# A change to a kernel

A Trainium2 kernel in Tile. Each change is traced through the code before it is run; then its result is given, and at the end why.

## The inputs

From the reference program:

~~~python
D_MODEL = 1024
BATCH = 1
SEQ = 256
DEPTH = 2
HEAD_DIM = 64
GROUP_W = D_MODEL // 4
MIX_W = 4 * GROUP_W
DIFF_HEADS = GROUP_W // HEAD_DIM
DIFF_QK_DIM = HEAD_DIM // 2
CONV_W = GROUP_W
CONV_KERNEL = 31
GMLP_HEADS = GROUP_W // HEAD_DIM
GMLP_W = GROUP_W
CHUNK = 128
FOX_HEADS = GROUP_W // HEAD_DIM
FOX_W = GROUP_W
D_FF = ((8 * D_MODEL // 3 + 127) // 128) * 128
Q_BLOCK = 128
N_MOD = 9
EPS = 1e-6
NEG_INF = -1e30
DIFF_Q0 = 0
DIFF_K0 = DIFF_Q0 + DIFF_HEADS * 2 * DIFF_QK_DIM
DIFF_V0 = DIFF_K0 + DIFF_HEADS * 2 * DIFF_QK_DIM
CONV0 = DIFF_V0 + DIFF_HEADS * HEAD_DIM
GMLP0 = CONV0 + 2 * CONV_W
FOX_Q0 = GMLP0 + 2 * GMLP_W
FOX_K0 = FOX_Q0 + FOX_W
FOX_V0 = FOX_K0 + FOX_W
FOX_F0 = FOX_V0 + FOX_W
IN_COLS = FOX_F0 + FOX_HEADS
HG_HEADS = 4
HG_DK = 128
HG_DV = 128
HG_WIDTH = HG_HEADS * HG_DK
HG_CHUNK = 64
AT_HEADS = 8
AT_KV_HEADS = 2
AT_HEAD_DIM = 64
AT_WIDTH = AT_HEADS * AT_HEAD_DIM
AT_KV_WIDTH = AT_KV_HEADS * AT_HEAD_DIM
WINDOW = 128
ATT_BLOCK = 128
def setup_inputs(seed=0):
    out = dict(first_inputs(seed))
    for name, value in second_inputs(seed + 1).items():
        if name != "x":
            out[name + "_2"] = value
    return out
def setup_inputs(seed=0):
    import zlib
    import numpy as np
    out = dict(_drawn_inputs(seed))
    spreads = {}
    factors = {'diff_qk_g': 5.321,
     'diff_out_g': 3.071,
     'conv_b': 4.621,
     'conv_norm_g': 3.65,
     'conv_norm_b': 8.0,
     'gmlp_norm_g': 7.01,
     'gmlp_norm_b': 8.0,
     'fox_qk_g': 8.0}
    for name, (base, spread) in spreads.items():
        noise = np.random.default_rng([zlib.crc32(name.encode()), seed]).standard_normal(out[name].shape)
        drawn = base * np.exp(spread * noise) if base else spread * noise
        out[name] = __import__('jax').numpy.asarray(drawn.astype(out[name].dtype))
    for name, factor in factors.items():
        out[name] = (out[name] * factor).astype(out[name].dtype)
    return out
~~~

## The kernel

This version passes the check below. Parts that the changes do not touch are left out, as marked.

~~~python
import math
from contextlib import ExitStack, contextmanager
import numpy as np
import concourse.bass as bass
import concourse.tile as tile
from concourse import mybir
from concourse._compat import with_exitstack
F32 = mybir.dt.float32
F32R = mybir.dt.float32r
BF16 = mybir.dt.bfloat16
U8 = mybir.dt.uint8
AF = mybir.ActivationFunctionType
ALU = mybir.AluOpType
AX = mybir.AxisListType
PSUM = bass.MemoryType.PSUM
S, D, DEPTH, DFF = 256, 1024, 2, 2816
NFF = DFF // 256
EPS = 1e-6
NEG = -1e30
TAPS = 31
FIRST = 3
AHEAD = 3
TAIL = 4
CONV_STEP = 2
BOOST = 30
PACEM = 3.0
NA = 2
TAIL1 = 3
NORM_WAIT = 5
PACE0 = 30.0
PACE1 = 31.0
NS2 = 62
NS1 = 5
NR = 3
Z1_COLS = {
    "conv": [(768, 1280)],
    "dqk": [(0, 512)],
    "vv": [(512, 768), (2304, 2560)],
    "fqk": [(1792, 2304)],
    "gmlp": [(1280, 1792)],
}
Z1_ORDER = ("conv", "dqk", "fqk", "vv", "gmlp")
Z1 = [(n, Z1_COLS[n]) for n in Z1_ORDER]
OUT1 = [0, 3, 2, 1]
MIX1 = ("diff", "conv", "gmlp", "fox")
_PERM = [(2048 + 64 * h, 2112 + 64 * h) for i in range(4) for h in (i, i + 4)]
Z2 = [
    ("hq", [(0, 512)]),
    ("hg", [(1536, 2048)]),
    ("hf", [(512, 1024)]),
    ("hi", [(1024, 1536)]),
    ("aq", _PERM),
    ("akv", [(2560, 2816)]),
    ("ga0", [(2816, 3328)]),
    ("ga1", [(3328, 3840)]),
    ("gb0", [(3840, 4352)]),
    ("gb1", [(4352, 4864)]),
]
LEV_A, LEV_B = (64, 32, 16, 8), (4, 2, 1)
def weight_plan():
    plan = []
    def cols(key, name, l, ranges):
        for i in range(2):
            plan.append((key + (i,), ("c", name, l, ranges, i)))
    def rows(key, name, l, i):
        plan.append((key + (i,), ("r", name, l, None, i)))
    for l in range(DEPTH):
        for f in (1, 2):
            def ranges(c):
                return [(256 * c, 256 * c + 256), (DFF + 256 * c, DFF + 256 * c + 256)]
            first = FIRST if (l, f) == (0, 1) else 0
            for i in range(2):
                for c in range(first):
                    plan.append((("b1", l, f"ffn{f}", c, i), ("c", f"ffn{f}_w_in", l, ranges(c), i)))
            for c in range(first, NFF):
                cols(("b1", l, f"ffn{f}", c), f"ffn{f}_w_in", l, ranges(c))
            for i in range(NFF):
                rows(("b1", l, f"ffn{f}o"), f"ffn{f}_w_out", l, i)
            if f == 1:
                for name, rng in Z1:
                    cols(("b1", l, name), "w_in", l, rng)
                for i in OUT1:
                    rows(("b1", l, "out"), "w_out", l, i)
    for l in range(DEPTH):
        for f in (1, 2):
            for c in range(NFF):
                for i in range(2):
                    plan.append((("b2", l, f"ffn{f}", c, i), ("g", f, l, c, i)))
            for i in range(NFF):
                rows(("b2", l, f"ffn{f}o"), f"w_ffn{f}_down_2", l, i)
            if f == 1:
                for name, ranges in Z2:
                    if name == "akv":
                        plan.append((("b2", l, name), ("k", "w_in_2", l, ranges, 0)))
                    else:
                        cols(("b2", l, name), "w_in_2", l, ranges)
                for i in range(2):
                    rows(("b2", l, "bh"), "w_branch_hgrn_2", l, i)
                for i in range(2):
                    plan.append((("b2", l, "ba", i), ("p", "w_branch_attn_2", l, None, i)))
                for i in range(4):
                    rows(("b2", l, "out"), "w_out_2", l, i)
    return plan
def phase_of(key):
    base = 6 * (key[0] == "b2") + 3 * key[1]
    return base + (0 if key[2].startswith("ffn1") else 2 if key[2].startswith("ffn2") else 1)
def pack_weights(inputs):
    out = []
    for _, (kind, name, l, ranges, i) in weight_plan():
# ... lines 110 to 114 left out
        elif kind in "ck":
            k = slice(512 * i, 512 * i + 512) if kind == "c" else slice(0, D)
            sub = np.concatenate([inputs[name][l, k, a:b] for a, b in ranges], axis=1)
        elif kind == "p":
            w = inputs[name][l]
            sub = np.concatenate([w[64 * h:64 * h + 64] for j in range(2) for h in (2 * i + j, 2 * i + j + 4)], axis=0)
        else:
            sub = inputs[name][l, 256 * i:256 * i + 256]
        n = sub.shape[0] // 128
        out.append(sub.reshape(2, n // 2, 128, -1).transpose(0, 2, 1, 3).reshape(2, 128, 1024))
    return np.stack(out)
_F1 = {}
# ... lines 127 to 131 left out
NCOL = sum(n for _, n in _F1.values())
def pack_cols(inp):
    out = np.zeros((128, NCOL), np.float32)
    def put(name, a):
        o, n = _F1[name]
        out[:a.shape[0], o:o + n] = a.reshape(a.shape[0], n)
    def fm(a):
        return a.reshape(-1, 128).T
    def rep(a, k):
        return np.concatenate([a] * k, axis=-1)
# ... lines 142 to 163 left out
def pack(inp):
# ... lines 165 to 172 left out
    def level(b):
        j, t = np.arange(128)[:, None], np.arange(128)[None, :]
        mid = t // (2 * b) * 2 * b + b
        return np.where(t >= mid, (j >= mid) & (j <= t), (j > t) & (j < mid)).astype(np.float32)
    s_, t_ = np.arange(128)[:, None], np.arange(128)[None, :]
    def pair(b):
        return (s_ // (2 * b) == t_ // (2 * b)) & (s_ % (2 * b) < b) & (t_ % (2 * b) >= b)
    d["lev"] = np.concatenate([level(b) for b in LEV_A] + [(s_ <= t_).astype(np.float32)] + [level(b) for b in LEV_B]
                              + [(s_ > t_).astype(np.float32)], 1)
    d["pred"] = np.concatenate([pair(16) | pair(32) | pair(64)] + [pair(b) for b in (8, 4, 2, 1)] + [s_ == t_],
                               1).astype(np.float32)
    dist = (np.arange(128)[:, None] + 128) - np.arange(256)[None, :]
    d["sbias"] = np.concatenate(
        [np.where((dist >= 0) & (dist < 128), np.float32(-(2.0 ** -(h + 1))) * dist.astype(np.float32), np.float32(NEG))
         for i in range(4) for h in (i, i + 4)], 1).astype(ml_dtypes.bfloat16)
    d["gains"] = inp["norm_gains_2"]
    d["lbs"] = inp["hgrn_lower_bounds_2"].reshape(1, 1024)
    q = np.arange(128)
    m = np.where(q[None, :] > q[:, None], np.float32(NEG), np.float32(0))
    z = np.zeros_like(m)
    d["bmask"] = np.concatenate([np.eye(128, dtype=np.float32), m, m, m, m, z, m, z, m], 1).astype(ml_dtypes.bfloat16)
    return {k: np.ascontiguousarray(v) for k, v in d.items()}
INS = ["ws", "cols", "x", "c", "adaw", "wf", "gmn", "wst", "bmask", "lev", "pred", "sbias", "gains", "lbs"]
@with_exitstack
def body(ctx, tc, ws, cols, x, c, adaw, wf, gmn, wst, bmask, lev, pred, sbias, gains, lbs, out, phases=range(12)):
    nc = tc.nc
    V, A, T = nc.vector, nc.scalar, nc.tensor
    phases = list(phases)
    order = [k for k, _ in weight_plan()]
    plan = {k: i for i, k in enumerate(order)}
    uid = [0]
    def nm(p):
        uid[0] += 1
        return f"{p}{uid[0]}"
    def pool(name, bufs=1, stack=ctx, **kw):
        return stack.enter_context(tc.tile_pool(name=name, bufs=bufs, **kw))
    const = pool("const")
    wr_p = pool("wr", NR)
    s2_p = pool("s2", NS2)
    s1_p = pool("s1", NS1)
    sm_p = pool("sm", 24)
    row_p = pool("row", 2)
    ps_p = pool("ps", 8, space=PSUM)
    def s2(shape=(128, 512), dt=F32):
        return s2_p.tile(list(shape), dt, tag="s2", name=nm("s"))
    def s1(shape=(128, 256), dt=F32):
        return s1_p.tile(list(shape), dt, tag="s1", name=nm("h"))
    def sm(n):
        return sm_p.tile([128, 32], F32, tag="sm", name=nm("m"))[:, 0:n]
    def tp(shape, dt=F32):
        return ps_p.tile(list(shape), dt, tag="ps", name=nm("t"))
    def accum():
        return ps_p.tile([128, 512], F32, tag="ps", name=nm("a"))
    def row_tile():
        return row_p.tile([128, D], F32, tag="row", name=nm("row"))
    h = const.tile([128, 2, D], F32, name="h")
    col_sb = const.tile([128, NCOL], F32, name="col_sb")
    def C(name, i=0, n=None):
        o, w = _F1[name]
        return col_sb[:, o + i:o + (w if n is None else i + n)]
    ident = C("ident")
    identb = const.tile([128, 128], BF16, name="identb")
    xh = const.tile([128, 8, S], F32R, name="xh")
    xl = const.tile([128, 8, S], F32R, name="xl")
    epsc = const.tile([128, 2], F32, name="epsc")
    V.memset(epsc[:, 0:1], EPS)
    V.memset(epsc[:, 1:2], 4.0 * EPS)
    @contextmanager
    def sooner(n):
        p0 = tc.cur_priority
        tc.cur_priority = p0 - n
        yield
        tc.cur_priority += n
    threads = []
    def advance(g):
        try:
            next(g)
        except StopIteration:
            threads.remove(g)
    def spawn(g):
        threads.append(g)
        advance(g)
    def pump():
        for g in list(threads):
            advance(g)
    def until(cond):
        while not cond():
            pump()
    jobs = []
    pace = [0.0, 0.0]
    def step():
        pace[1] += pace[0]
        for _ in range(min(int(pace[1]), len(jobs))):
            jobs.pop(0)()
        pace[1] -= int(pace[1])
    def split(dst_h, dst_l, src):
        A.copy(dst_h, src)
        V.tensor_tensor(out=dst_l, in0=src, in1=dst_h.bitcast(F32), op=ALU.subtract)
    loaded = {}
    nxt = [min((plan[k] for k in plan if phase_of(k) in phases), default=0)]
    end = 1 + max((plan[k] for k in plan if phase_of(k) in phases), default=0)
    def load_next():
        res = []
        for i in range(2):
            raw = wr_p.tile([128, 1024], F32, tag="wr", name=nm("wr"))
            nc.sync.dma_start(out=raw, in_=ws[nxt[0], i])
            for j in range(2):
                hi, lo = s2(dt=F32R), s2(dt=F32R)
                split(hi, lo, raw[:, 512 * j:512 * j + 512])
                res.append((hi, lo))
        loaded[order[nxt[0]]] = res
        nxt[0] += 1
    def weights(key):
        while nxt[0] <= min(plan[key] + AHEAD, end - 1):
            load_next()
        step()
        return loaded.pop(key)
    def mm3(acc, a, b, wh, wl, start, stop):
        T.matmul(acc, a, wh, start=start, stop=False)
        T.matmul(acc, a, wl, start=False, stop=False)
        T.matmul(acc, b, wh, start=False, stop=stop)
    def mm_cols(acc, w, k, t):
        hi, lo = w[k // 4][k % 4]
        ts = slice(128 * t, 128 * t + 128)
        mm3(acc[t], xh[:, k, ts], xl[:, k, ts], hi, lo, k == 0, k == 7)
    def gemm_cols(key):
        acc = [accum(), accum()]
        w = [None, None]
        for k in range(8):
            if k % 4 == 0:
                w[k // 4] = weights(key + (k // 4,))
            for t in range(2):
                mm_cols(acc, w, k, t)
            if k % 2:
                pump()
        return acc
    def gemm_pair(key0, key1):
        acc = [[accum(), accum()] for _ in range(2)]
        w = {}
        for t in range(2):
            until(lambda: t in normed)
            for n, key in enumerate((key0, key1)):
                if t == 0:
                    w[n] = [weights(key + (i,)) for i in range(2)]
                for k in range(8):
                    mm_cols(acc[n], w[n], k, t)
                    if k % 2:
                        pump()
        normed.clear()
        return acc
    def gemm_rows(keys, src, tail, fin, ready=None):
        acc = [[accum(), accum()] for _ in range(2)]
        n = len(keys)
        held = []
        def run(w, i, ts_):
            gh, gl = src(i)
            for j in range(2):
                for t in ts_:
                    t_ = slice(128 * t, 128 * t + 128)
                    for m in range(2):
                        hi, lo = w[2 * j + m]
                        mm3(acc[t][m], gh[:, j, t_], gl[:, j, t_], hi, lo, i == 0 and j == 0, i == n - 1 and j == 1)
                pump()
        for i, key in enumerate(keys):
            w = weights(key)
            if i < n - tail:
                run(w, i, (0, 1))
            else:
                run(w, i, (0,))
                held.append((w, i))
        fin(0, acc[0])
        if ready is not None:
            until(ready)
        for w, i in held:
            run(w, i, (1,))
        fin(1, acc[1])
    def rsqrt(dst, src, scale, eps=0):
        n = src.shape[1]
        v, a = sm(n), sm(n)
        A.activation(a, src, AF.Ln, scale=scale, bias=epsc[:, eps:eps + 1])
        A.activation(a, a, AF.Exp, scale=-0.5)
        V.tensor_scalar(out=v, in0=src, scalar1=scale, scalar2=(1.0, 4.0)[eps] * EPS, op0=ALU.mult, op1=ALU.add)
        V.tensor_tensor(out=v, in0=v, in1=a, op=ALU.mult)
        V.scalar_tensor_tensor(out=v, in0=v, scalar=-0.5, in1=a, op0=ALU.mult, op1=ALU.mult)
        V.scalar_tensor_tensor(out=dst, in0=v, scalar=1.5, in1=a, op0=ALU.add, op1=ALU.mult)
    def tables(name):
        tc.keep_in_program_order(A.preload_act_table_set(name))
    def ln_exp():
        tables("natural_log_exp_and_others")
    def row_rstd(halves, half=False, boost=0):
        ss = sm(2)
        for i, src in enumerate(halves):
            junk = s1([128, 512], BF16)
            A.activation(junk, src, AF.Square, accum_out=ss[:, i:i + 1])
        r = sm(1)
        with sooner(boost):
            V.tensor_tensor(out=r, in0=ss[:, 0:1], in1=ss[:, 1:2], op=ALU.add)
            rsqrt(r, r, (4.0 if half else 1.0) / D, 1 if half else 0)
        return r
    def hh(t, q):
        return h[:, t, 512 * q:512 * q + 512]
    def transposed(src):
        ps = tp([128, 4, 128])
        for j in range(4):
            T.transpose(ps[:, j], src[:, 128 * j:128 * j + 128], ident)
        return ps
    rows = {}
    normed = set()
    def deferred(ph):
        return ph >= 6 and ph % 3 != 1
    def norm_a(ph, t):
        res = []
        if deferred(ph):
            for q in range(2):
                xs = s2()
                V.tensor_tensor(out=xs, in0=hh(t, q), in1=rows["pre", ph][:, 512 * q:512 * q + 512], op=ALU.mult)
                res.append(xs)
            rows["r", ph, t] = row_rstd([hh(t, 0), hh(t, 1)])
            return res
        r = row_rstd([hh(t, 0), hh(t, 1)])
        for q in range(2):
            xs = s2()
            if ph < 6:
                V.tensor_scalar(out=xs, in0=hh(t, q), scalar1=r, scalar2=None, op0=ALU.mult)
            else:
                V.scalar_tensor_tensor(out=xs, in0=hh(t, q), scalar=r, in1=rows["pre", ph][:, 512 * q:512 * q + 512],
                                       op0=ALU.mult, op1=ALU.mult)
            res.append(xs)
        return res
    def norm_b(ph, t, q, xs):
        ts = slice(128 * t, 128 * t + 128)
        ks = slice(4 * q, 4 * q + 4)
        ps = transposed(xs)
        if ph >= 6:
            split(xh[:, ks, ts], xl[:, ks, ts], ps)
            return
        l, n = divmod(ph, 3)
        xt = s2([128, 4, 128])
        for j in range(4):
            k = 4 * q + j
            assert (l, 24 * n + k) in known and (l, 24 * n + 8 + k) in known
            a, b = an[l][:, 8 * n + k:8 * n + k + 1], mod[l][:, 24 * n + k:24 * n + k + 1]
            A.activation(xt[:, j], ps[:, j], AF.Identity, scale=a, bias=b)
        A.copy(xh[:, ks, ts], xt)
        V.tensor_tensor(out=xl[:, ks, ts], in0=xt, in1=xh[:, ks, ts].bitcast(F32), op=ALU.subtract)
    def boundary(ph, t, acc):
        if ph < 6 and t == 0:
            rows["post", ph] = gate_row(ph // 3, ph % 3)
        g = rows["post", ph]
        if ph >= 6:
            r = row_rstd(acc, ph % 3 != 1, BOOST)
        for m in range(2):
            y = s2()
            gm = g[:, 512 * m:512 * m + 512]
            if ph < 6:
                V.tensor_tensor(out=y, in0=acc[m], in1=gm, op=ALU.mult)
                with sooner(BOOST):
                    V.tensor_tensor(out=hh(t, m), in0=hh(t, m), in1=y, op=ALU.add)
            else:
                with sooner(BOOST):
                    V.scalar_tensor_tensor(out=y, in0=acc[m], scalar=r, in1=gm, op0=ALU.mult, op1=ALU.mult)
                    V.tensor_tensor(out=hh(t, m), in0=hh(t, m), in1=y, op=ALU.add)
            if ph == phases[-1]:
                nc.sync.dma_start(out=out[128 * t:128 * t + 128, 512 * m:512 * m + 512], in_=hh(t, m))
        if ph == phases[-1]:
            return
        with sooner(BOOST):
            xs = norm_a(ph + 1, t)
        for _ in range(NORM_WAIT):
            yield
        for q in range(2):
            norm_b(ph + 1, t, q, xs[q])
        normed.add(t)
    def fin(ph):
        return lambda t, acc: spawn(boundary(ph, t, acc))
    def ffn(ph, first=None):
        blk, l, f = ("b1", "b2")[ph // 6], ph % 6 // 3, 1 if ph % 3 == 0 else 2
        g_t = {}
        def post(n, acc):
            gs = []
            for t in range(2):
                g = s1()
                if deferred(ph):
                    r = rows["r", ph, t]
                    A.activation(g, acc[t][:, 0:256], AF.Silu, scale=r)
                    V.scalar_tensor_tensor(out=g, in0=acc[t][:, 256:512], scalar=r, in1=g, op0=ALU.mult, op1=ALU.mult)
                else:
                    A.activation(g, acc[t][:, 0:256], AF.Silu)
                    V.tensor_tensor(out=g, in0=acc[t][:, 256:512], in1=g, op=ALU.mult)
                gs.append(g)
            if n == NFF - 1:
                ln_exp()
            yield
            yield
            ps = to_features(gs)
            gh, gl = s2([128, 2, S], F32R), s2([128, 2, S], F32R)
            split(gh, gl, ps)
            g_t[n] = (gh, gl)
        def key(n):
            return (blk, l, f"ffn{f}", n)
        if first is None:
            first = gemm_pair(key(0), key(1))
        for n, acc in enumerate(first):
# ... lines 476 to 479 left out
        def src(i):
            until(lambda: i in g_t)
            return g_t[i]
        gemm_rows([(blk, l, f"ffn{f}o", i) for i in range(NFF)], src, TAIL, fin(ph))
    def to_features(src):
        ps = tp([128, 2, S])
        for t in range(2):
            for i in range(2):
                T.transpose(ps[:, i, 128 * t:128 * t + 128], src[t][:, 128 * i:128 * i + 128], ident)
        return ps
    def bc(ap, n):
        return ap.unsqueeze(2).to_broadcast([ap.shape[0], ap.shape[1], n])
    def heads(ap, e):
        return ap.rearrange("p (g e) -> p g e", e=e)
    def mixed_slot(src, gain=None):
        gh, gl = s2([128, 2, S], F32R), s2([128, 2, S], F32R)
        if gain is None:
            split(gh, gl, src)
        else:
            A.activation(gh, src, AF.Copy, scale=gain)
            V.scalar_tensor_tensor(out=gl, in0=src, scalar=gain, in1=gh.bitcast(F32), op0=ALU.mult, op1=ALU.subtract)
        return gh, gl
    def exp_rows(ps, n, nmx, sums, cols, floor=None):
        pb = s2([128] + list(ps.shape[1:]))
        V.tensor_reduce(out=nmx, in_=ps, axis=AX.X, op=ALU.max, negate=True)
        if floor is not None:
            V.tensor_tensor(out=nmx, in0=nmx, in1=floor, op=ALU.min)
        for i in range(n):
            A.activation(pb[:, i], ps[:, i], AF.Exp, bias=nmx[:, i:i + 1], accum_out=sums[:, cols[i]:cols[i] + 1])
        return [pb[:, i] for i in range(n)]
    def keys_first(p):
        ps = tp([128, 4, 128])
        for i in range(4):
            T.transpose(ps[:, i], p[i], ident)
        pt = s2([128, 4, 128])
        A.copy(pt, ps)
        return pt
    first_block = ctx.enter_context(ExitStack())
    mod = [const.tile([128, 72], F32, name=f"mod{l}") for l in range(2)]
    an = [const.tile([128, 24], F32, name=f"an{l}") for l in range(2)]
    c1 = pool("c1", 1, first_block)
    ada_p = pool("ada", NA, first_block)
    cond = c1.tile([128, D], F32, name="cond")
    spill = c1.tile([128, D], BF16, name="spill")
    known = set()
    def ada_chunk(l, n):
        raw = ada_p.tile([128, D], F32, tag="ada", name=nm("ada"))
        nc.sync.dma_start(out=raw, in_=adaw[l, n])
        ins = V.tensor_tensor_reduce(out=spill, in0=raw, in1=cond, scale=1.0, scalar=0.0, op0=ALU.mult, op1=ALU.add,
                                     accum_out=mod[l][:, n:n + 1])
        tc.keep_in_program_order(ins)
    def ada_finish(l, n, w):
        s = slice(n, n + w)
        seg, o = n // 8, n % 8
        known.update((l, m) for m in range(n, n + w))
        V.tensor_tensor(out=mod[l][:, s], in0=mod[l][:, s], in1=C("ada_b", 72 * l + n, w), op=ALU.add)
        k, kind = seg // 3, seg % 3
        if kind == 1:
            V.scalar_tensor_tensor(out=an[l][:, 8 * k + o:8 * k + o + w], in0=mod[l][:, s], scalar=1.0,
                                   in1=C("norm_g", 24 * l + 8 * k + o, w), op0=ALU.add, op1=ALU.mult)
        elif kind == 2 and k != 1:
            V.tensor_scalar(out=mod[l][:, s], in0=mod[l][:, s], scalar1=0.5, scalar2=None, op0=ALU.mult)
    def ada_jobs(l, seg):
        res = [lambda n=n: ada_chunk(l, n) for n in range(8 * seg, 8 * seg + 8)]
        last = res[-1]
        res[-1] = lambda: (last(), ada_finish(l, 8 * seg, 8))
        return res
    def gate_row(l, k):
        gb = row_tile()
        for q in range(2):
            ps = tp([128, 4, 128])
            for j in range(4):
                n = 24 * k + 16 + 4 * q + j
                assert (l, n) in known
                T.transpose(ps[:, j], mod[l][:, n:n + 1].to_broadcast([128, 128]), ident)
            A.copy(gb[:, 512 * q:512 * q + 512], ps.rearrange("p a b -> p (a b)"))
        return gb
    def gain_row(l, i):
        g = row_tile()
        nc.sync.dma_start(out=g, in_=gains[l, i:i + 1].to_broadcast([128, D]))
        return g
# ... lines 561 to 567 left out
        acc = [[accum(), accum()] for _ in range(FIRST)]
# ... lines 569 to 588 left out
    def setup1():
        nc.sync.dma_start(out=identb, in_=bmask[:, 0:128])
        g = {}
        bm = c1.tile([128, 1024], BF16, name="bm")
        nc.sync.dma_start(out=bm, in_=bmask[:, 128:1152])
        g["mask"] = (bm[:, 0:512], bm[:, 512:1024])
        wf_sb = c1.tile([128, 2, 8, 4], F32, name="wf_sb")
        nc.sync.dma_start(out=wf_sb, in_=wf)
        g["wf"] = [c1.tile([128, 2, 8, 4], F32R, name=f"wf{i}") for i in range(2)]
        split(*g["wf"], wf_sb)
        g["ones"] = c1.tile([4, S], F32, name="ones4")
        V.memset(g["ones"], 1.0)
        g["ypad"] = c1.tile([128, 2, TAPS - 1 + S], F32, name="ypad")
        V.memset(g["ypad"], 0.0)
        mg = c1.tile([128, 2, 3], F32, name="mg")
        neglam = c1.tile([128, 2], F32, name="neglam")
        dog = c1.tile([128, 2], F32, name="dog")
        cvh = c1.tile([128, 8], F32, name="cvh")
# ... lines 607 to 628 left out
        V.tensor_scalar(out=cvh[:, 0:4], in0=C("conv_g"), scalar1=0.5, scalar2=None, op0=ALU.mult)
        V.tensor_scalar(out=cvh[:, 4:8], in0=C("conv_nb"), scalar1=0.5, scalar2=None, op0=ALU.mult)
        g.update(mg=mg, neglam=neglam, dog=dog, cvh=cvh)
        return g
    def mix1(ph):
# ... lines 634 to 636 left out
        def gmlp_consts():
            g = c1.tile([128, 2, 256], F32, tag="gmn", name=nm("gmn"))
            nc.sync.dma_start(out=g,
                              in_=gmn.rearrange("o (l a b) -> o l a b", l=2, a=2)[:, l].to_broadcast([128, 2, 256]))
            w = c1.tile([128, 4, 128], F32, tag="wst", name=nm("wst"))
            nc.sync.dma_start(out=w, in_=wst[:, l])
            V.tensor_tensor(out=w, in0=w, in1=C("tri").unsqueeze(1).to_broadcast([128, 4, 128]), op=ALU.mult)
            return g, w
        def layer_norms(srcs):
# ... lines 646 to 656 left out
            return res
        def conv(acc):
            ys = []
            for t in range(2):
# ... lines 661 to 697 left out
            got["conv"] = mixed_slot(u)
        def gmlp(acc, consts):
            gain, wm = consts
            gs, os_ = [], []
# ... lines 702 to 722 left out
        def qk_norms(acc, group):
            n = 512 // group
            r = sm(2 * n)
            res = [s2(), s2()]
            for t in range(2):
                A.activation(res[t], acc[t], AF.Square)
                V.tensor_reduce(out=r[:, n * t:n * t + n], in_=heads(res[t], group), axis=AX.X, op=ALU.add)
            rsqrt(r, r, 1.0 / group)
            for t in range(2):
                V.tensor_tensor(out=heads(res[t], group), in0=heads(acc[t], group),
                                in1=bc(r[:, n * t:n * t + n], group), op=ALU.mult)
            return res
        def weighted(pts, v):
            o = tp([128, 4, 64])
            for i in range(4):
                for kt, pt in enumerate(pts):
                    T.matmul(o[:, i], pt[:, i], v[kt][:, 64 * i:64 * i + 64], start=kt == 0, stop=kt == len(pts) - 1)
            return o
# ... lines 741 to 813 left out
        def fox(acc):
# ... lines 815 to 817 left out
            yield
            kT = s2([128, 2, S])
            qm = []
            for t in range(2):
                ps = transposed(zs[t])
                A.copy(kT[:, :, 128 * t:128 * t + 128], ps[:, 2:4])
                q = s2([128, 2, 2, 128])
                for i in range(2):
                    A.activation(q[:, :, i], ps[:, 0:2], AF.Copy, scale=mg[:, l, 1 + i:2 + i])
                qm.append(q)
            yield
            p, r = [[], []], []
            for t in range(2):
# ... lines 831 to 833 left out
                for b in range(4 // per):
                    ps = tp([128, per, keys])
                    T.matmul(ps.rearrange("p a b -> p (a b)"), identb, G1["mask"][t], start=True, stop=False)
                    for i in range(per):
                        g = b * per + i
                        T.matmul(ps[:, i], ident[0:4, g:g + 1].to_broadcast([4, 128]), cum[:, 0:keys], start=False,
                                 stop=False)
                        T.matmul(ps[:, i], qm[t][:, g // 2, g % 2], kT[:, g // 2, 0:keys], start=False,
                                 stop=i == per - 1)
                    p[t] += exp_rows(ps, per, sm(per), sums, range(b * per, b * per + per))
                    yield
                r.append(sm(4))
                V.reciprocal(out=r[t], in_=sums)
            yield
# ... lines 848 to 859 left out
        def values(acc):
            for t in range(2):
                got["v", t] = s2()
                A.copy(got["v", t], acc[t])
            yield
        take = {"conv": conv, "dqk": diff, "vv": values, "fqk": fox, "gmlp": lambda acc: gmlp(acc, gc)}
        names = [n for n, _ in Z1]
        for name, acc in zip(names, gemm_pair(*[("b1", l, n) for n in names[:2]])):
            spawn(take[name](acc))
        for name in names[2:]:
            spawn(take[name](gemm_cols(("b1", l, name))))
        def src(i):
            name = MIX1[OUT1[i]]
            until(lambda: name in got)
            return got[name]
        gemm_rows([("b1", l, "out", i) for i in OUT1], src, TAIL1, fin(ph))
    def setup2():
        g = {}
        lev_h = c2.tile([128, 1152], F32R, name="lev_h")
        for a, b in [(0, 512), (512, 1024), (1024, 1152)]:
            st = s2()
            nc.sync.dma_start(out=st[:, 0:b - a], in_=lev[:, a:b])
            A.copy(lev_h[:, a:b], st[:, 0:b - a])
        pr = c2.tile([128, 6, 128], U8, name="pr")
        for a, b in [(0, 4), (4, 6)]:
            st = s2()
            n = 128 * (b - a)
            nc.sync.dma_start(out=st[:, 0:n], in_=pred[:, 128 * a:128 * b])
            V.tensor_copy(out=pr[:, a:b].rearrange("p a b -> p (a b)"), in_=st[:, 0:n])
        sb = c2.tile([128, 8, 256], BF16, name="sb")
        nc.sync.dma_start(out=sb, in_=sbias.rearrange("p (a b) -> p a b", a=8))
        lb = c2.tile([128, 2, 512], F32, name="lb")
        nc.sync.dma_start(out=lb, in_=lbs.rearrange("o (a b) -> o a b", a=2).to_broadcast([128, 2, 512]))
        dx, ex = s2(), s2()
        V.tensor_tensor(out=dx, in0=lb[:, 1], in1=lb[:, 0], op=ALU.subtract)
# ... lines 895 to 897 left out
        V.scalar_tensor_tensor(out=lb[:, 0], in0=dx, scalar=0.0, in1=ex, op0=ALU.max, op1=ALU.add)
        V.tensor_scalar(out=lb[:, 0], in0=lb[:, 0], scalar1=-1.0, scalar2=None, op0=ALU.mult)
        V.scalar_tensor_tensor(out=lb[:, 1], in0=dx, scalar=0.0, in1=ex, op0=ALU.min, op1=ALU.subtract)
        msk = c2.tile([128, 2], F32, name="msk")
        V.tensor_scalar(out=msk, in0=C("maskf"), scalar1=0.125, scalar2=None, op0=ALU.mult)
        nsink = c2.tile([128, 16], F32, name="nsink")
        V.tensor_scalar(out=nsink, in0=C("sink"), scalar1=-1.0, scalar2=None, op0=ALU.mult)
        hgn = c2.tile([128, 2], F32, name="hgn")
        V.tensor_scalar(out=hgn, in0=C("hgain"), scalar1=0.5, scalar2=None, op0=ALU.mult)
        g.update(lev=lev_h, pr=pr, sb=sb, lb=lb, msk=msk, nsink=nsink, hgn=hgn)
        return g
    def mix2(ph):
        l = ph % 6 // 3
        got = {}
        def heads_T(src):
            o = s2([128, 4, 128])
            A.copy(o, transposed(src))
            return o
        def twice_silu(acc):
            y = s2()
            A.activation(y, acc, AF.Tanh, scale=0.5)
            V.scalar_tensor_tensor(out=y, in0=y, scalar=1.0, in1=acc, op0=ALU.add, op1=ALU.mult)
            return y
        def queries(acc):
            qs = [twice_silu(acc[t]) for t in range(2)]
            yield
            yield
            got["q"] = [heads_T(q) for q in qs]
        def gates(acc):
            lb = G2["lb"]
            lf, ks = [], []
            for t in range(2):
# ... lines 930 to 945 left out
                parts = [lf_p.tile([128, 512], F32R, tag="lf", name=nm("lf")) for _ in range(2)]
                split(*parts, ls)
                lf.append(parts)
                ks.append(nk)
            yield
            yield
            got["lf"] = lf
            got["k"] = [heads_T(k) for k in ks]
        def hgrn():
            lf, kT, qT, v, sg = got["lf"], got["k"], got["q"], got["hv"], got["sg"]
            far, sts = [], []
            for t in range(2):
                E = {b: s2([128, 4, 128]) for b in LEV_A + LEV_B + (128,)}
                tail = (128,) + LEV_B if t else LEV_B + (128,)
                for i in range(4):
                    hs = slice(128 * i, 128 * i + 128)
                    for levs, o in ((LEV_A, 0), (tail, 512 if t else 640)):
                        ps = tp([128, 4, 128])
                        for n in range(2):
                            T.matmul(ps.rearrange("p a b -> p (a b)"), lf[t][n][:, hs], G2["lev"][:, o:o + 512],
                                     start=n == 0, stop=n == 1)
                        for n, b in enumerate(levs):
                            A.activation(E[b][:, i], ps[:, n], AF.Exp)
                    if i % 2:
                        yield
                def weigh(b):
                    for c_, src in ((0, kT[t]), (1, qT[t])):
                        ev = E[b].rearrange("p h (n c b) -> p (h n) c b", c=2, b=b)[:, :, c_]
                        sv = src.rearrange("p h (n c b) -> p (h n) c b", c=2, b=b)[:, :, c_]
                        V.tensor_tensor(out=ev, in0=ev, in1=sv, op=ALU.mult)
                for b in (64, 32, 16):
                    weigh(b)
                st = s2([128, 4, 128])
                V.memset(st, 0.0)
                for b in (8, 4):
                    weigh(b)
                yield
                ps = tp([128, 4, 128])
                for i in range(4):
                    T.matmul(ps[:, i], E[16][:, i], E[16][:, i], start=True, stop=True)
                    for o in (0, 64):
                        T.matmul(ps[o:o + 32, i, o + 32:o + 64], E[32][:, i, o:o + 32], E[32][:, i, o + 32:o + 64],
                                 start=True, stop=True)
                    T.matmul(ps[0:64, i, 64:128], E[64][:, i, 0:64], E[64][:, i, 64:128], start=True, stop=True)
                def place(n, ps):
                    V.copy_predicated(out=st, mask=G2["pr"][:, n].unsqueeze(1).to_broadcast([128, 4, 128]), data=ps)
                place(0, ps)
                for b in (2, 1):
                    weigh(b)
                V.tensor_tensor(out=E[128], in0=E[128], in1=(qT if t else kT)[t], op=ALU.mult)
                far.append(E[128])
                for n, b in enumerate((8, 4, 0, 2, 1)):
                    ps = tp([128, 4, 128])
                    for i in range(4):
                        a, c_ = (E[b][:, i], E[b][:, i]) if b else (kT[t][:, i], qT[t][:, i])
                        T.matmul(ps[:, i], a, c_, start=True, stop=True)
                    place({8: 1, 4: 2, 2: 3, 1: 4, 0: 5}[b], ps)
                    if n % 2:
                        yield
                sts.append(st)
            ps = tp([128, 4, 128])
            for i in range(4):
                T.matmul(ps[:, i], far[0][:, i], far[1][:, i], start=True, stop=True)
            sf = s2([128, 4, 128])
            A.copy(sf, ps)
            on = []
            for t in range(2):
                ps = tp([128, 4, 128])
                for i in range(4):
                    hs = slice(128 * i, 128 * i + 128)
                    T.matmul(ps[:, i], sts[t][:, i], v[t][:, hs], start=True, stop=t == 0)
                    if t:
                        T.matmul(ps[:, i], sf[:, i], v[0][:, hs], start=False, stop=True)
                sq = s2([128, 4, 128])
                A.activation(sq, ps, AF.Square)
                r = sm(4)
                V.tensor_reduce(out=r, in_=sq, axis=AX.X, op=ALU.add)
                rsqrt(r, r, 1.0 / 128)
                o = s2([128, 4, 128])
                V.tensor_tensor(out=o, in0=ps, in1=bc(r, 128), op=ALU.mult)
                V.tensor_tensor(out=o, in0=o, in1=sg[t].rearrange("p (a b) -> p a b", a=4), op=ALU.mult)
                on.append(o.rearrange("p a b -> p (a b)"))
                yield
            yield
            for n in range(2):
                ps = to_features([o[:, 256 * n:256 * n + 256] for o in on])
                got["oh", n] = mixed_slot(ps, G2["hgn"][:, l:l + 1])
        def swa_queries(acc):
            zs = []
            for t in range(2):
                z = s2()
                A.copy(z, acc[t])
                zs.append(z)
            yield
            qm = []
            for t in range(2):
                ps = transposed(zs[t])
                q = []
                for n in range(2):
                    qi = s2([128, 2, 2, 128])
                    V.tensor_tensor(out=qi, in0=ps[:, 2 * n:2 * n + 2].unsqueeze(2).to_broadcast([128, 2, 2, 128]),
                                    in1=G2["msk"].unsqueeze(1).unsqueeze(3).to_broadcast([128, 2, 2, 128]),
                                    op=ALU.mult)
                    q.append(qi)
                qm.append(q)
                yield
            got["aq"] = qm
        def swa_kv():
            w = weights(("b2", l, "akv"))
            acc = accum().rearrange("p (t n) -> p t n", t=2)
            for t in range(2):
                ts = slice(128 * t, 128 * t + 128)
                for k in range(8):
                    hi, lo = w[k // 2]
                    o = 256 * (k % 2)
                    mm3(acc[:, t], xh[:, k, ts], xl[:, k, ts], hi[:, o:o + 256], lo[:, o:o + 256], k == 0, k == 7)
                    if k == 7:
                        pump()
            return acc
        def swa(acc):
            kv = s2([128, 2, 256])
            A.copy(kv, acc)
            yield
            ps = tp([128, S])
            for t in range(2):
                T.transpose(ps[:, 128 * t:128 * t + 128], kv[:, t, 0:128], ident)
            kT = s1()
            A.copy(kT, ps)
            yield
            while "aq" not in got:
                yield
            on = []
            nsink = G2["nsink"][:, 8 * l:8 * l + 8]
            for t in range(2):
                qm = got["aq"][t]
                keys = 128 * (t + 1)
                per = 512 // keys
                nmx, sums = sm(8), sm(8)
                p = []
                for b in range(8 // per):
                    ps = tp([128, per, keys])
                    T.matmul(ps, identb, G2["sb"][:, b * per:b * per + per, 256 - keys:256], start=True, stop=False)
                    gs = slice(b * per, b * per + per)
                    for i in range(per):
                        g = b * per + i
                        T.matmul(ps[:, i], qm[g // 4][:, g // 2 % 2, g % 2], kT[:, 0:keys], start=False,
                                 stop=i == per - 1)
                    p += exp_rows(ps, per, nmx[:, gs], sums, range(b * per, b * per + per), nsink[:, gs])
# ... lines 1094 to 1111 left out
                V.tensor_tensor(out=heads(o, 64), in0=ps, in1=bc(r, 64), op=ALU.mult)
                on.append(o)
                yield
            for n in range(2):
# ... lines 1116 to 1120 left out
        spawn(gates(gemm_cols(("b2", l, "hf"))))
        acc = gemm_cols(("b2", l, "hi"))
        got["hv"] = []
        for t in range(2):
            v = s2()
            A.activation(v, acc[t], AF.Copy, scale=0.5)
            got["hv"].append(v)
        until(lambda: "k" in got and "q" in got)
        spawn(hgrn())
        spawn(swa_queries(gemm_cols(("b2", l, "aq"))))
# ... lines 1131 to 1138 left out
        def gated(w, t, acc):
            for m in range(2):
                g = gate[w, m, t]
                V.scalar_tensor_tensor(out=g, in0=g, scalar=1.0, in1=acc[m], op0=ALU.add, op1=ALU.mult)
        def src(name):
            def f(i):
                until(lambda: (name, i) in got)
                return got[name, i]
            return f
        mixed = []
        def merge(t, acc):
            gated("b", t, acc)
            for m in range(2):
                V.tensor_tensor(out=gate["a", m, t], in0=gate["a", m, t], in1=gate["b", m, t], op=ALU.add)
            ts = slice(128 * t, 128 * t + 128)
            yield
            yield
            if t == 0:
                mixed.extend((s2([128, 2, S], F32R), s2([128, 2, S], F32R)) for _ in range(4))
            for m in range(2):
                ps = transposed(gate["a", m, t])
                for i in range(2):
                    gh, gl = mixed[2 * m + i]
                    A.activation(gh[:, :, ts], ps[:, 2 * i:2 * i + 2], AF.Copy, scale=0.5)
                    V.scalar_tensor_tensor(out=gl[:, :, ts], in0=ps[:, 2 * i:2 * i + 2], scalar=0.5,
                                           in1=gh[:, :, ts].bitcast(F32), op0=ALU.mult, op1=ALU.subtract)
            got["merged", t] = True
        gemm_rows([("b2", l, "bh", i) for i in range(2)], src("oh"), 0, lambda t, acc: gated("a", t, acc))
        gemm_rows([("b2", l, "ba", i) for i in range(2)], src("oa"), 2, lambda t, acc: spawn(merge(t, acc)))
        ln_exp()
        until(lambda: ("merged", 0) in got)
        gemm_rows([("b2", l, "out", i) for i in range(4)], lambda i: mixed[i], 4, fin(ph),
                  lambda: ("merged", 1) in got)
    rest = {0: [2, 4, 3, 5, 7, 6], 2: [8, 10, 9], 3: [11, 13, 12, 14, 16, 15], 5: [17]}
    row_p0 = phases[0]
    starts = None
    G1 = G2 = c2 = lf_p = None
    if row_p0 < 6:
        nc.sync.dma_start(out=cond, in_=c.to_broadcast([128, D]))
        A.activation(cond, cond, AF.Silu)
        ln_exp()
# ... lines 1180 to 1182 left out
    if row_p0 < 6:
        if row_p0 == 0:
            starts = start()
            G1 = setup1()
        else:
            G1 = setup1()
            segs = {1: [0, 1, 4, 3, 5, 7, 6], 2: [7, 6, 8], 3: [10, 9], 4: [13, 12, 14, 16, 15], 5: [16, 15, 17]}[row_p0]
# ... lines 1190 to 1192 left out
    def open_second():
        nonlocal G2, c2, lf_p
        first_block.close()
        if row_p0 >= 6:
            nc.sync.dma_start(out=identb, in_=bmask[:, 0:128])
        c2 = pool("c2")
        lf_p = pool("lf", 4)
    for ph in phases:
        if ph == 6 or (ph == row_p0 and ph > 6):
            open_second()
            ln_exp()
            G2 = setup2()
        if ph == row_p0 and ph:
            if ph >= 6:
                rows["pre", ph] = gain_row(ph % 6 // 3, 2 * (ph % 3))
# ... lines 1208 to 1213 left out
        if ph < 6:
            if ph != row_p0 or ph in (0, 3):
                for sg_ in rest.get(ph, []):
                    jobs.extend(ada_jobs(sg_ // 9, sg_ % 9))
            pace[0] = len(jobs) / (PACE0 if ph == 0 else PACEM if ph == 1 else PACE1)
            rows["post", ph] = None
        else:
            rows["post", ph] = gain_row(ph % 6 // 3, 2 * (ph % 3) + 1)
        if ph + 1 in phases and ph + 1 >= 6:
            rows["pre", ph + 1] = gain_row((ph + 1) % 6 // 3, 2 * ((ph + 1) % 3))
        if ph % 3 == 1:
            (mix1 if ph < 6 else mix2)(ph)
        else:
            ffn(ph, starts if ph == 0 else None)
    until(lambda: not threads)
def build(tc, aps, out, **kw):
    body(tc, *[aps[n] for n in INS], out, **kw)
def kernel(**inputs):
# ... lines 1232 to 1237 left out
    aps = {k: nc.dram_tensor("in_" + k, v.shape, _mybir.dt.from_np(v.dtype), kind="ExternalInput").ap()
           for k, v in arrays.items()}
    out = nc.dram_tensor("out_0", (S, D), F32, kind="ExternalOutput").ap()
# ... lines 1241 to 1245 left out
~~~

## The check

Each version is built for the chip and then run in the instruction-level simulator with its race detector on. The run must end, and the outputs must be finite and agree with the reference within bounds. A version can fail by a data race, a semaphore race, a deadlock, NaN or inf, wrong values, a read of memory that it has not written, or a refusal by the build. The simulator fills memory that was never written with NaN and refuses most reads of bytes that still belong to an earlier tile. Tile gives a tile its slot at its first write; tiles of one tag take their slots in the order in which the code first writes them, while other ready work may be reordered; a deadlock over slots is found when the kernel is built.

## Change 1, to the kernel above

~~~diff
--- before.py
+++ after.py
@@ -19,10 +19,10 @@
 NEG = -1e30
 TAPS = 31
 FIRST = 3
-AHEAD = 3
+AHEAD = 4
 TAIL = 4
 CONV_STEP = 2
-BOOST = 30
+BOOST = 250
 PACEM = 3.0
 NA = 2
 TAIL1 = 3
~~~

### Trace

1. The diff, in order.
   - `AHEAD = 3` becomes `AHEAD = 4`. It is read only in `weights`, in `while nxt[0] <= min(plan[key] + AHEAD, end - 1)`. It touches tag "wr" (3 slots), tag "s2" (62 slots) and the `loaded` dictionary.
   - `BOOST = 30` becomes `BOOST = 250`. It is read in `row_rstd(acc, ..., BOOST)` and in three `with sooner(BOOST)` blocks of `boundary`. It touches scheduling priority only, on work that writes "sm", "s1", "s2" and `h`.

2. Loads per call. At the first `weights` call, at `plan[key] = 6`, entries 6..9 were loaded before and 6..10 are loaded now. In the middle, at index p, the call loads only p+4. At the end, `end - 1` caps the index, so `ws[nxt[0], i]` stays in bounds. One extra entry is therefore held throughout.

3. Size of an entry. `load_next` makes 2 raw tiles of tag "wr" and 4 pairs `hi, lo`, which is 8 "s2" tiles of 2048 bytes. After `loaded.pop(key)`, 4 entries stay loaded instead of 3: 32 s2 slots instead of 24. With the entry in use the count is 40 instead of 32, leaving 22 of 62 for everything else.

4. Does the extra raw tile block? "wr" has 3 slots, and each raw tile is read by its two `split` calls right away. Its release depends only on those copies, which need s2 slots. No cycle arises in "wr" alone.

5. Can s2 slots deadlock? The danger is a new weight tile, written first in code order, that waits for a slot whose last reader comes later and itself needs a newer s2 tile. `gemm_pair` holds two keys of two entries each: 4 entries in use, 32 slots. At its last `weights` call 4 more are loaded, another 32. The total is 64, above 62.

6. That count is followed through the code. For t=0, n=0, entries p and p+1 are popped and their matmuls on t=0 are traced. For n=1, entries p+2 and p+3 are popped; at p+3 the loads reach p+7. Live or requested are p..p+7, 8 entries × 8 = 64. The matmuls of t=1 read entries p..p+3 again, so none of the 32 is released before t=1 runs.

7. What must t=1 wait for? `until(lambda: t in normed)` requires `boundary` for t=1 to have been traced: `xs = norm_a(ph + 1, t)` takes two s2 tiles, and for ph+1 < 6 `norm_b` takes `xt = s2([128, 4, 128])` twice. If their first writes are traced after the load of p+7, they queue behind 64 weight tiles in a 62-slot tag. Those tiles hold until t=1 matmuls, which need `xh[:, :, 128:256]`, written from `xt`.

8. When does that tracing happen? `fin(1, acc[1])` spawns `boundary`, and `advance` runs it at once to the first yield, so both `xs` tiles of t=1 precede `gemm_pair`. `NORM_WAIT = 5` yields follow. On t=0, `until` pumps until t=0 is normed. It was spawned at `fin(0, ...)`, before the held runs: tail 4 gives 4×2 = 8 pumps, more than 5, so t=0 is normed already after an FFN. For t=1 no pump comes before `gemm_pair`; the first four pumps are in n=0. The n=1 weights are fetched after those 4 pumps. At the fifth advance the for loop makes its fifth yield, and the sixth runs `norm_b`.

9. Advances of t=1: spawn reaches yield 1, four pumps of n=0 reach yield 5. `norm_b` of t=1 is thus traced at the first pump of n=1, after both `weights(key + (i,))` calls of n=1. Its `xt` tiles are first written after p+7.

10. Could earlier code release the two missing slots? Slots held by p..p+3 are needed by t=1. Entries p+4..p+7 are needed later still. The 63rd and 64th tiles have no slot that can ever free before `xh` of t=1 is written, and `xh` needs `xt`, 65th in order. Before the change p+6 was the furthest: 7×8 = 56, leaving 6 slots for two `xs` and the `xt` tiles, which fits.

11. Does every pair reach this? Phase 0 uses `starts`, whose `start` is partly left out. Phase 1, `mix1`, calls `gemm_pair` on "conv" and "dqk", with two entries each, and phase 2 calls it with key(0), key(1). In phase 1 the plan continues far past p+7, so the cap does not help. t=1 `norm_b` also uses `xt`, since ph+1 = 1 < 6.

12. BOOST. `tc.cur_priority` is shifted and restored by the same n. Dependencies stay tracked, and first writes within a tag keep code order, so no value or ordering fault follows. It cannot create slots.

13. Weighing: the s2 cycle at the first `gemm_pair`, 64 weight tiles in 62 slots with t=1 matmuls behind a 65th tile, is certain on every schedule and independent of the omitted lines. The forecast is a deadlock over slots, found at build.

Verdict before the run: it deadlocks (chance of passing: 3 in 100).

### Result

The version deadlocked.

~~~text
DeadlockException: Deadlock detected!
Tile gmn1853_7291 (needed by I-7292, InstDMACopy from kernel.py::639) is waiting for a slot of tag 'gmn' of pool 'c1' (bufs=1); all of that tag's slots are held by gmn569_2259.
Tile wst1854_7293 (needed by I-7294, InstDMACopy from kernel.py::642) is waiting for a slot of tag 'wst' of pool 'c1' (bufs=1); all of that tag's slots are held by wst570_2261.
Tile s618_2384 (needed by I-2386, InstTensorCopy from kernel.py::269) is waiting for a slot of tag 's2' of pool 's2' (bufs=62); all of that tag's slots are held by s496_1975, s497_1976, s498_1979, s499_1980, s501_1985, s502_1986, s503_1989, s504_1990, s508_2013, s509_2014, s510_2017, s511_2018, s513_2023, s514_2024, s515_2027, s516_2028, s520_2053, s521_2054, s522_2057, s523_2058, s525_2063, s526_2064, s527_2067, s528_2068, s531_2088, s532_2089, s533_2092, s534_2093, s536_2098, s537_2099, s538_2102, s539_2103, s576_2270, s577_2271, s578_2274, s579_2275, s581_2280, s582_2281, s583_2284, s584_22 [cut]
Tile wr649_2581 (needed by I-2582, InstDMACopy from kernel.py::278) is waiting for a slot of tag 'wr' of pool 'wr' (bufs=3); all of that tag's slots are held by wr615_2378, wr633_2510, wr638_2520.
Tile ada943_3665 (needed by I-3666, InstDMACopy from kernel.py::527) is waiting for a slot of tag 'ada' of pool 'ada' (bufs=2); all of that tag's slots are held by ada911_3575, ada922_3598.
If the tiles on a line above must be live at the same time, raise bufs= for their tag or give some of them another tag.
  line 1241, in kernel: with _tile.TileContext(nc) as tc:
~~~

## Trying a fix

Steps 5 to 10 found it: `s618` is the third "s2" tile of `wr615`, the second raw tile of entry p+7. Entries p to p+6 and six tiles of p+7 make 62. The printed holders, cut after `s583`, fit; `AHEAD = 4` set it off.

~~~diff
--- before.py
+++ after.py
@@ -283,6 +283,7 @@
         loaded[order[nxt[0]]] = res
         nxt[0] += 1
-    def weights(key):
-        while nxt[0] <= min(plan[key] + AHEAD, end - 1):
+    def weights(key, pair=False):
+        lead = AHEAD if key[2].startswith("ffn") and not pair else AHEAD - 1
+        while nxt[0] <= min(plan[key] + lead, end - 1):
             load_next()
         step()
@@ -314,5 +315,5 @@
             for n, key in enumerate((key0, key1)):
                 if t == 0:
-                    w[n] = [weights(key + (i,)) for i in range(2)]
+                    w[n] = [weights(key + (i,), True) for i in range(2)]
                 for k in range(8):
                     mm_cols(acc[n], w[n], k, t)
~~~

In a pair the loads again end at p+6, so 56 weight tiles leave six slots for `xs` and `xt`. Mixers keep lead 3, since their live tiles also share the 62 slots. FFN columns and rows keep lead 4: at the start of the rows five entries and eleven `g_t` pairs make exactly 62, and the `held` rows free slots without any later tile. The remaining risk is a later FFN phase; `BOOST = 250` moves only priority. Chance of passing: 87 in 100.

The patched version passed the check.

The pass confirms that capping the look-ahead removes the deadlock with `BOOST = 250` kept; the patched version was not run on a chip. It cures the fault but gives up the fourth entry of lead in both kinds of `gemm_pair` and in the mixers. No run tested the mixer cap alone, so its need is unproven. No other printed place needs mending, though `AHEAD = 5` would bring a lead of 4 back to the pair.

## Why change 1 failed

Tiles of one tag are first written in code order, as the stated check says. A tile that waits for a slot therefore holds back each later one of its tag, even one whose work would free the slot. Before the change the last loads of the pair stopped one entry earlier, and the slots left over let `xt` be written, then `xh`, then the `t = 1` matmuls that release the weights.

On a chip. The build stops while the instructions are being ordered, so no program exists and nothing reaches a chip.

The trace in hindsight. The forecast's cause is the real one, and steps 5 to 10, which decided it, hold. Step 12's clearing of `BOOST = 250` is now borne out: the patched version keeps it and passes. Step 11 set phase 0 aside on `start`, which is partly left out. That the fault lies in the first `gemm_pair` of `mix1`, and that the "wr" slots are a consequence, is read from the order of the numbers in the tile names. The "gmn", "wst" and "ada" lines are likely consequences too. The runs show no second fault.

To carry over. When a prefetch distance grows and prefetched tiles share a tag with working tiles, count tiles at the call that holds the most entries at once, and check whether a tile needed to release them is first written after the prefetch.
